# Evacuation of the feature-major matmul accumulator in `mm_feat`: which engine reads which half of PSUM

A Trainium2 kernel in Tile, reviewed for correctness before it was run.

## The reference

~~~python
import math
import jax, jax.numpy as jnp
from jax import lax
import numpy as np
D_MODEL = 1024
BATCH = 1
SEQ = 256
DEPTH = 2
MEM_LEN = 256
CHUNK = 64
Q_BLOCK = 128
ROPE_THETA = 10000.0
EPS = 1e-6
NEG_BIG = -1e30
DIFF_HEADS = 8
DIFF_HD = 64
DIFF_VD = 2 * DIFF_HD
DIFF_W = DIFF_HEADS * DIFF_VD
LRU_W = D_MODEL
LRU_BLOCKS = 8
LRU_BW = LRU_W // LRU_BLOCKS
CONV_W = 4
RG_C = 8.0
XATTN_HEADS = 4
XATTN_HD = D_MODEL // XATTN_HEADS
XATTN_W = XATTN_HEADS * XATTN_HD
N_BRANCH = 3
D_FF = 4 * D_MODEL
IN_SPLITS = (
    2 * DIFF_HEADS * DIFF_HD,
    2 * DIFF_HEADS * DIFF_HD,
    DIFF_W,
    LRU_W,
    LRU_W,
    XATTN_W,
    N_BRANCH * D_MODEL,
)
N_IN = sum(IN_SPLITS)
kernel_name = 'hybrid_diffattn_rglru_memxattn_gated'
def rms_norm(x, g):
    xf = x.astype(jnp.float32)
    y = xf * lax.rsqrt(jnp.mean(xf * xf, axis=-1, keepdims=True) + EPS)
    return (y * g.astype(jnp.float32)).astype(x.dtype)
def in_projection(h, w):
    outs = []
    start = 0
    for n in IN_SPLITS:
        outs.append(h @ w[:, start:start + n])
        start += n
    return outs
def rope_tables(seq_len):
    half = DIFF_HD // 2
    pos = jnp.arange(seq_len, dtype=jnp.float32)
    inv = 1.0 / (ROPE_THETA ** (jnp.arange(half, dtype=jnp.float32) / half))
    ang = pos[:, None] * inv[None, :]
    return jnp.cos(ang), jnp.sin(ang)
def apply_rope(t, cos, sin):
    half = DIFF_HD // 2
    c = cos[:, None, None, :]
    s = sin[:, None, None, :]
    tf = t.astype(jnp.float32)
    t1, t2 = tf[..., :half], tf[..., half:]
    return jnp.concatenate([t1 * c - t2 * s, t2 * c + t1 * s], axis=-1).astype(t.dtype)
def diff_attention(q, k, v, lam, subln_g, lam_init):
    B, S = q.shape[0], q.shape[1]
    nq = S // Q_BLOCK
    scale = DIFF_HD ** -0.5
    qt = q.transpose(3, 0, 2, 1, 4)
    kt = k.transpose(3, 0, 2, 1, 4)
    k1, k2 = kt[0], kt[1]
    vt = v.transpose(0, 2, 1, 3)
    qblocks = qt.reshape(2, B, DIFF_HEADS, nq, Q_BLOCK, DIFF_HD).transpose(3, 0, 1, 2, 4, 5)
    key_chunk = jnp.arange(S) // CHUNK
    def block(args):
        qb, idx = args
        q_chunk = (idx * Q_BLOCK + jnp.arange(Q_BLOCK)) // CHUNK
        mask = key_chunk[None, :] <= q_chunk[:, None]
        s1 = jnp.einsum('bhqd,bhkd->bhqk', qb[0], k1).astype(jnp.float32) * scale
        s2 = jnp.einsum('bhqd,bhkd->bhqk', qb[1], k2).astype(jnp.float32) * scale
        p1 = jax.nn.softmax(jnp.where(mask, s1, NEG_BIG), axis=-1)
        p2 = jax.nn.softmax(jnp.where(mask, s2, NEG_BIG), axis=-1)
        p = p1 - lam * p2
        return jnp.einsum('bhqk,bhkv->bhqv', p.astype(vt.dtype), vt)
    out = lax.map(block, (qblocks, jnp.arange(nq)))
    out = out.transpose(1, 0, 3, 2, 4).reshape(B, S, DIFF_HEADS, DIFF_VD)
    out = rms_norm(out, subln_g) * (1.0 - lam_init)
    return out.reshape(B, S, DIFF_W)
def causal_conv(x, w, b):
    S = x.shape[1]
    xp = jnp.pad(x, ((0, 0), (CONV_W - 1, 0), (0, 0)))
    y = xp[:, 0:S] * w[0]
    for t in range(1, CONV_W):
        y = y + xp[:, t:t + S] * w[t]
    return y + b
def rg_lru(x, wa, ba, wi, bi, lam):
    B, S, W = x.shape
    xf = x.astype(jnp.float32)
    xb = xf.reshape(B, S, LRU_BLOCKS, LRU_BW)
    r = jax.nn.sigmoid(jnp.einsum('bsnc,ncd->bsnd', xb, wa.astype(jnp.float32)).reshape(B, S, W)
                       + ba.astype(jnp.float32))
    i = jax.nn.sigmoid(jnp.einsum('bsnc,ncd->bsnd', xb, wi.astype(jnp.float32)).reshape(B, S, W)
                       + bi.astype(jnp.float32))
    log_a = -RG_C * r * jax.nn.softplus(-lam.astype(jnp.float32))
    a = jnp.exp(log_a)
    u = jnp.sqrt(-jnp.expm1(2.0 * log_a)) * (i * xf)
    def combine(left, right):
        a_l, u_l = left
        a_r, u_r = right
        return a_l * a_r, a_r * u_l + u_r
    _, hs = lax.associative_scan(combine, (a, u), axis=1)
    return hs.astype(x.dtype)
def memory_attention(zq, mem, g_mem, w_kv):
    B, S = zq.shape[0], zq.shape[1]
    M = mem.shape[1]
    q = zq.reshape(B, S, XATTN_HEADS, XATTN_HD)
    kv = (rms_norm(mem, g_mem) @ w_kv).reshape(B, M, 2, XATTN_HEADS, XATTN_HD)
    s = jnp.einsum('bshd,bmhd->bhsm', q, kv[:, :, 0]).astype(jnp.float32) * (XATTN_HD ** -0.5)
    p = jax.nn.softmax(s, axis=-1)
    o = jnp.einsum('bhsm,bmhd->bshd', p.astype(q.dtype), kv[:, :, 1])
    return o.reshape(B, S, XATTN_W)
def setup_inputs(seed: int = 0) -> dict:
    key = jax.random.key(seed)
    ks = iter(jax.random.split(key, 40))
    f32 = jnp.float32
    def nrm(shape, scale):
        return jax.random.normal(next(ks), shape, f32) * scale
    def gain(shape):
        return 1.0 + 0.05 * jax.random.normal(next(ks), shape, f32)
    x = jax.random.normal(next(ks), (BATCH, SEQ, D_MODEL), f32)
    mem = jax.random.normal(next(ks), (BATCH, MEM_LEN, D_MODEL), f32)
    u = jax.random.uniform(next(ks), (DEPTH, LRU_W), f32, minval=0.9, maxval=0.999)
    a0 = u ** (1.0 / RG_C)
    rg_lambda = jnp.log(a0) - jnp.log1p(-a0)
    return {
        'x': x,
        'mem': mem,
        'norm_mix_pre': gain((DEPTH, D_MODEL)),
        'norm_mix_post': gain((DEPTH, D_MODEL)),
        'norm_mlp_pre': gain((DEPTH, D_MODEL)),
        'norm_mlp_post': gain((DEPTH, D_MODEL)),
        'norm_mem': gain((DEPTH, D_MODEL)),
        'w_in': nrm((DEPTH, D_MODEL, N_IN), D_MODEL ** -0.5),
        'b_gate': nrm((DEPTH, N_BRANCH, D_MODEL), 0.1),
        'lambda_q1': nrm((DEPTH, DIFF_HD), 0.1),
        'lambda_k1': nrm((DEPTH, DIFF_HD), 0.1),
        'lambda_q2': nrm((DEPTH, DIFF_HD), 0.1),
        'lambda_k2': nrm((DEPTH, DIFF_HD), 0.1),
        'diff_subln': gain((DEPTH, DIFF_VD)),
        'conv_w': nrm((DEPTH, CONV_W, LRU_W), CONV_W ** -0.5),
        'conv_b': nrm((DEPTH, LRU_W), 0.02),
        'rg_wa': nrm((DEPTH, LRU_BLOCKS, LRU_BW, LRU_BW), LRU_BW ** -0.5),
        'rg_ba': nrm((DEPTH, LRU_W), 0.1),
        'rg_wi': nrm((DEPTH, LRU_BLOCKS, LRU_BW, LRU_BW), LRU_BW ** -0.5),
        'rg_bi': nrm((DEPTH, LRU_W), 0.1),
        'rg_lambda': rg_lambda,
        'w_kv_mem': nrm((DEPTH, D_MODEL, 2 * XATTN_W), D_MODEL ** -0.5),
        'w_proj_attn': nrm((DEPTH, DIFF_W, D_MODEL), DIFF_W ** -0.5),
        'w_proj_lru': nrm((DEPTH, LRU_W, D_MODEL), LRU_W ** -0.5),
        'w_proj_mem': nrm((DEPTH, XATTN_W, D_MODEL), XATTN_W ** -0.5),
        'w_out': nrm((DEPTH, D_MODEL, D_MODEL), D_MODEL ** -0.5),
        'w_mlp_up': nrm((DEPTH, D_MODEL, D_FF), D_MODEL ** -0.5),
        'w_mlp_down': nrm((DEPTH, D_FF, D_MODEL), D_FF ** -0.5),
    }
def reference(x, mem, norm_mix_pre, norm_mix_post, norm_mlp_pre, norm_mlp_post, norm_mem,
              w_in, b_gate, lambda_q1, lambda_k1, lambda_q2, lambda_k2, diff_subln,
              conv_w, conv_b, rg_wa, rg_ba, rg_wi, rg_bi, rg_lambda, w_kv_mem,
              w_proj_attn, w_proj_lru, w_proj_mem, w_out, w_mlp_up, w_mlp_down):
    B, S, _ = x.shape
    cos, sin = rope_tables(S)
    for l in range(DEPTH):
        h = rms_norm(x, norm_mix_pre[l])
        zq, zk, zv, zx, zy, zxq, zg = in_projection(h, w_in[l])
        q = apply_rope(zq.reshape(B, S, DIFF_HEADS, 2, DIFF_HD), cos, sin)
        k = apply_rope(zk.reshape(B, S, DIFF_HEADS, 2, DIFF_HD), cos, sin)
        v = zv.reshape(B, S, DIFF_HEADS, DIFF_VD)
        lam_init = 0.8 - 0.6 * math.exp(-0.3 * l)
        lam = (jnp.exp(jnp.sum(lambda_q1[l].astype(jnp.float32) * lambda_k1[l].astype(jnp.float32)))
               - jnp.exp(jnp.sum(lambda_q2[l].astype(jnp.float32) * lambda_k2[l].astype(jnp.float32)))
               + lam_init)
        y_attn = diff_attention(q, k, v, lam, diff_subln[l], lam_init)
        xc = causal_conv(zx, conv_w[l], conv_b[l])
        y_lru = rg_lru(xc, rg_wa[l], rg_ba[l], rg_wi[l], rg_bi[l], rg_lambda[l]) * jax.nn.gelu(zy)
        y_mem = memory_attention(zxq, mem, norm_mem[l], w_kv_mem[l])
        gates = jax.nn.sigmoid(zg.reshape(B, S, N_BRANCH, D_MODEL) + b_gate[l])
        merged = (gates[:, :, 0] * (y_attn @ w_proj_attn[l])
                  + gates[:, :, 1] * (y_lru @ w_proj_lru[l])
                  + gates[:, :, 2] * (y_mem @ w_proj_mem[l]))
        x = x + rms_norm(merged @ w_out[l], norm_mix_post[l])
        h = rms_norm(x, norm_mlp_pre[l])
        a = jax.nn.relu(h @ w_mlp_up[l])
        x = x + rms_norm((a * a) @ w_mlp_down[l], norm_mlp_post[l])
    return x
_drawn_inputs = setup_inputs
def setup_inputs(seed=0):
    import zlib
    import numpy as np
    out = dict(_drawn_inputs(seed))
    spreads = {}
    factors = {'norm_mem': 6.607,
     'lambda_k1': 13.75,
     'rg_ba': 28.264,
     'rg_bi': 13.903,
     'diff_subln': 5.463,
     'conv_b': 4.204,
     'lambda_q2': 8.0,
     'lambda_k2': 8.0,
     'rg_wa': 2.879}
    for name, (base, spread) in spreads.items():
        noise = np.random.default_rng([zlib.crc32(name.encode()), seed]).standard_normal(out[name].shape)
        drawn = base * np.exp(spread * noise) if base else spread * noise
        out[name] = __import__('jax').numpy.asarray(drawn.astype(out[name].dtype))
    for name, factor in factors.items():
        out[name] = (out[name] * factor).astype(out[name].dtype)
    return out
~~~

## The kernel before

This version passed the check below.

~~~python
import math
from contextlib import ExitStack, nullcontext
import concourse.bass as bass
import concourse.tile as tile
from concourse import mybir
from concourse._compat import with_exitstack
from concourse.masks import make_identity
F32 = mybir.dt.float32
F32R = mybir.dt.float32r
I32 = mybir.dt.int32
AF = mybir.ActivationFunctionType
ALU = mybir.AluOpType
AX = mybir.AxisListType
DEPTH = 2
D = 1024
S = 256
HEADS = 8
XH = 4
EPS = 1e-6
NEG_BIG = -1e30
RG_C = 8.0
P_MIX, P_MLP, P_MEM, P_CONV, P_CB, P_BA, P_BI, P_LAM, P_BG = 0, 1, 2, 3, 7, 8, 9, 10, 11
NVEC = 14
AHEAD = 5
def layer_plan(l):
    out = []
    if l == 0:
        out += kv_plan(0)
    out += [("xq", j) for j in range(4)]
    out += [("x", j) for j in range(4)]
    out += [("rg", 0)]
    out += [("y", j) for j in range(4)]
    for nm in "qkv":
        out += [(nm, j) for j in range(4)]
    for b, pj in ((2, "pm"), (1, "pl"), (0, "pa")):
        for j in range(4):
            out += [("g%d" % b, j), (pj, j)]
    out += [("wo", j) for j in range(4)]
    return out
def kv_plan(l):
    return [("mk", j) for j in range(4)] + [("mv", j) for j in range(4)]
def full_plan():
    out = []
    for l in range(DEPTH):
        out += [(l,) + c for c in layer_plan(l)]
        if l + 1 < DEPTH:
            out += [(l + 1,) + c for c in kv_plan(l + 1)[:4]]
        out += [(l, "up", j) for j in range(16)]
        out += [(l, "dn", j) for j in range(16)]
        if l + 1 < DEPTH:
            out += [(l + 1,) + c for c in kv_plan(l + 1)[4:]]
    return out
@with_exitstack
def trunk(ctx, tc, x_in, xt_in, mem_in, memt_in, w_in, par_in, lamv_in, post_in, rope_in, out):
    nc = tc.nc
    act, dve, pe, pool = nc.scalar, nc.vector, nc.tensor, nc.gpsimd
    const = ctx.enter_context(tc.tile_pool(name="const", bufs=1))
    p_raw = ctx.enter_context(tc.tile_pool(name="raw", bufs=3))
    p_hl = ctx.enter_context(tc.tile_pool(name="hl", bufs=5))
    p_pair = ctx.enter_context(tc.tile_pool(name="pair", bufs=6))
    p_tmp = ctx.enter_context(tc.tile_pool(name="tmp", bufs=9))
    p_sm = ctx.enter_context(tc.tile_pool(name="sm", bufs=4))
    ps_acc = ctx.enter_context(tc.tile_pool(name="psacc", bufs=2, space=bass.MemoryType.PSUM))
    ps_sc = ctx.enter_context(tc.tile_pool(name="pssc", bufs=1, space=bass.MemoryType.PSUM))
    ps_at = ctx.enter_context(tc.tile_pool(name="psat", bufs=2, space=bass.MemoryType.PSUM))
    def pair(name):
        return p_pair.tile([128, 4096], F32R, tag="pair", name=name)
    def hi(t):
        return t[:, 0:2048]
    def lo(t):
        return t[:, 2048:4096]
    def hl(t):
        return t.rearrange("p (s k n) -> p s k n", s=2, k=8)
    def duo(name):
        t = p_pair.tile([128, 4096], F32, tag="pair", name=name)
        return t[:, 0:2048], t[:, 2048:4096]
    def a8(name):
        return duo(name)[0]
    def f8(t):
        return t.rearrange("p (k n) -> p k n", k=8)
    def tmp(name, dt=F32):
        return p_tmp.tile([128, 512], dt, tag="tmp", name=name)
    def sm(name, n):
        return p_sm.tile([128, n], F32, tag="sm_" + name, name=name)
    def sc():
        return ps_sc.tile([128, 1024], F32, tag="sc", name="sc")
    def acc():
        return ps_acc.tile([128, 2, 512], F32, tag="acc", name="acc")
    def acc_tok():
        a = acc()
        return [a[:, t, :] for t in range(2)]
    def at():
        return ps_at.tile([128, 512], F32, tag="at", name="at")
    ident = const.tile([128, 128], F32, name="ident")
    make_identity(nc, ident)
    ones = const.tile([128, 128], F32, name="ones")
    dve.memset(ones, 1.0)
    par_all = const.tile([128, DEPTH * NVEC * 8 + DEPTH], F32, name="par")
    nc.sync.dma_start(out=par_all, in_=par_in)
    par = par_all[:, 0:DEPTH * NVEC * 8].rearrange("p (l v k) -> p l v k", l=DEPTH, v=NVEC)
    subln = par_all[:, DEPTH * NVEC * 8:DEPTH * NVEC * 8 + DEPTH]
    rope = const.tile([128, 2, 256], F32, name="rope")
    lamv = tmp("lamv").rearrange("p (l c d) -> p l c d", l=DEPTH, c=4)
    xt = const.tile([128, 2, 1024], F32, name="xt")
    mem_t = {}
    def load_memt(l):
        t = mem_t[l] = a8("mem")
        n = 4 if l == 0 else 1
        for i in range(n):
            sl = slice(i * 2048 // n, (i + 1) * 2048 // n)
            nc.sync.dma_start(out=t[:, sl], in_=memt_in[:, sl])
            yield
    def load_rows(dst, src):
        for i in range(2):
            nc.sync.dma_start(out=dst[:, i, :], in_=src[i * 128:(i + 1) * 128, :])
    plan = full_plan()
    state = {"dma": 0, "split": 0, "use": 0, "side": [], "ahead": AHEAD, "hold": None}
    raw_t, hl_t = {}, {}
    def issue_dma(i):
        if plan[i][1] == "rg":
            t = a8("rgw")
        else:
            t = p_raw.tile([128, 2048], F32, tag="raw", name="raw")
        if i > 0:
            nc.sync.dma_start(out=t, in_=w_in[i])
        raw_t[i] = t
        return t
    def issue_split(u):
        i, half = divmod(u, 2)
        if plan[i][1] == "rg":
            hl_t[u] = raw_t[i]
            return
        r = raw_t[i][:, half * 1024:(half + 1) * 1024]
        h = p_hl.tile([128, 1024], F32R, tag="wh", name="wh")
        l = p_hl.tile([128, 1024], F32R, tag="wl", name="wl")
        for sl in ((slice(0, 512), slice(512, 1024)) if u == 0 else (slice(0, 1024),)):
            act.copy(h[:, sl], r[:, sl])
            with tc.issue_after(state["hold"]) if state["hold"] is not None else nullcontext():
                dve.tensor_tensor(l[:, sl], r[:, sl], h[:, sl].bitcast(F32), op=ALU.subtract)
        hl_t[u] = (h, l)
    def weights(l, name, j, half):
        u = state["use"]
        i = u // 2
        assert plan[i] == (l, name, j) and u % 2 == half, (plan[i], (l, name, j, half))
        while state["dma"] < min(i + 4, len(plan)):
            issue_dma(state["dma"])
            state["dma"] += 1
        while state["split"] < min(u + state["ahead"], 2 * len(plan)):
            issue_split(state["split"])
            state["split"] += 1
        state["use"] += 1
        return hl_t.pop(u)
    def after():
        return tc.issue_after(state["mm"].ins)
    def side(gen, every=1):
        job = {"gen": gen, "every": every, "n": 0}
        state["side"].append(job)
        return job
    def step(job):
        with after():
            try:
                next(job["gen"])
            except StopIteration:
                state["side"].remove(job)
    def tick():
        for job in list(state["side"]):
            job["n"] += 1
            if job["n"] > 0 and job["n"] % job["every"] == 0:
                step(job)
    def flush(job):
        while job in state["side"]:
            step(job)
    def split_to(hi, lo, src, scale=None):
        if scale is None:
            act.copy(hi, src)
            dve.tensor_tensor(lo, src, hi.bitcast(F32), op=ALU.subtract)
        else:
            act.activation(out=hi, in_=src, func=AF.Copy, scale=scale)
            dve.scalar_tensor_tensor(lo, src, scale, hi.bitcast(F32), op0=ALU.mult, op1=ALU.subtract)
    def mm_feat(key, a):
        ps = acc()
        av = hl(a)
        for j in range(2):
            wh, wl = (f8(t) for t in weights(*key, j))
            o = ps[:, j, :]
            for k in range(8):
                pe.matmul(o.rearrange("p (s n) -> p s n", s=2), wh[:, k, :], av[:, :, k, :], start=(k == 0), stop=False)
                state["mm"] = pe.matmul(o[:, 0:256], wl[:, k, :], av[:, 0, k, :], start=False, stop=(k == 7))
            if j == 0:
                tick()
        z = tmp("z")
        dve.tensor_copy(two(z), ps[:, :, 0:256])
        dve.tensor_tensor(two(z), two(z), ps[:, :, 256:512], op=ALU.add)
        return z
    def mm_tok(pss, key, a_of, first, last, apart=False):
        def part(half, t, w):
            wh, wl = (a.rearrange("p (k n) -> p k n", k=2) for a in w)
            sl = slice(t * 128, (t + 1) * 128)
            for k in range(2):
                ah, al = a_of(2 * half + k)
                pe.matmul(pss[t], ah[:, sl], wh[:, k, :], start=(first and half == 0 and k == 0), stop=False)
                pe.matmul(pss[t], ah[:, sl], wl[:, k, :], start=False, stop=False)
                m = pe.matmul(pss[t], al[:, sl], wh[:, k, :], start=False, stop=(last and half == 1 and k == 1))
                state["mm"] = m
        if apart:
            ws = [weights(*key, half) for half in range(2)]
            for t in range(2):
                for half in range(2):
                    part(half, t, ws[half])
            return
        for half in range(2):
            w = weights(*key, half)
            for t in range(2):
                part(half, t, w)
            if half == 0:
                tick()
    def parts(a, k):
        return hl(a)[:, 0, k, :], hl(a)[:, 1, k, :]
    def rsqrt(ss, n, mul):
        v = sm("nv", n)
        dve.tensor_scalar(v, ss, mul, EPS, op0=ALU.mult, op1=ALU.add)
        y = sm("ny", n)
        a = sm("na", n)
        dve.tensor_scalar(y.bitcast(I32), v.bitcast(I32), 1, None, op0=ALU.logical_shift_right)
        dve.tensor_scalar(y.bitcast(I32), y.bitcast(I32), -1, 0x5F3759DF, op0=ALU.mult, op1=ALU.add)
        for _ in range(3):
            dve.tensor_tensor(a, y, y, op=ALU.mult)
            dve.scalar_tensor_tensor(a, a, -0.5, v, op0=ALU.mult, op1=ALU.mult)
            dve.scalar_tensor_tensor(y, a, 1.5, y, op0=ALU.add, op1=ALU.mult)
        return y
    def rsqrt2(v):
        n = v.shape[1]
        y, a = sm("ry", n), sm("ra", n)
        act.activation(out=y, in_=v, func=AF.Sqrt)
        dve.reciprocal(y, y)
        dve.tensor_tensor(a, y, y, op=ALU.mult)
        dve.scalar_tensor_tensor(a, a, -0.5, v, op0=ALU.mult, op1=ALU.mult)
        dve.scalar_tensor_tensor(y, a, 1.5, y, op0=ALU.add, op1=ALU.mult)
        return y
    def transposed(src, gain, a):
        for j in range(4):
            ps = at()
            for i in range(2):
                for t in range(2):
                    f = 2 * j + i
                    pe.transpose(ps[:, i * 256 + t * 128:i * 256 + (t + 1) * 128], src[:, t, f * 128:(f + 1) * 128], ident)
            for i in range(2):
                f = 2 * j + i
                split_to(hl(a)[:, 0, f, :], hl(a)[:, 1, f, :], ps[:, i * 256:(i + 1) * 256], gain[:, f:f + 1])
            yield
    def rms(src, junk):
        ss = sm("ss", 2)
        for t in range(2):
            act.activation(out=junk[:, t, :], in_=src[:, t, :], func=AF.Square, scale=1.0 / 32,
                           accum_out=ss[:, t:t + 1])
        dve.tensor_scalar(ss, ss, EPS, None, op0=ALU.add)
        return rsqrt2(ss)
    def normed(src):
        hat = a8("hat").rearrange("p (t n) -> p t n", t=2)
        r = rms(src, hat)
        dve.tensor_scalar(hat[:, 0, :], src[:, 0, :], r[:, 0:1], None, op0=ALU.mult)
        act.activation(out=hat[:, 1, :], in_=src[:, 1, :], func=AF.Copy, scale=r[:, 1:2])
        return hat
    def row_of(r, row):
        ps = at()
        for t in range(2):
            dg = p_sm.tile([128, 128], F32, tag="diag", name="diag", bufs=1)
            dve.tensor_scalar(dg, ident, r[:, t:t + 1], None, op0=ALU.mult)
            pe.matmul(ps[:, t * 128:(t + 1) * 128], ones, dg, start=True, stop=True)
        act.copy(row, ps[:, 0:256])
    def rows2(row):
        return row.unsqueeze(1).to_broadcast([128, 2, 256])
    def two(ap):
        return ap.rearrange("p (i n) -> p i n", i=2)
    def post_begin(l, which):
        gb, yg = duo("post")
        gb = gb[:, 0:1024]
        act.dma_start(out=gb, in_=post_in[2 * l + which].partition_broadcast(128))
        return gb, sm("ss4", 4), yg.rearrange("p (n t m) -> p n t m", n=2, t=2)
    def post_half(st, n, pss):
        gb, ss4, yg = st
        with tc.high_priority():
            for t in range(2):
                j = tmp("junk")
                act.activation(out=j, in_=pss[t], func=AF.Square, scale=1.0 / 32,
                               accum_out=ss4[:, 2 * n + t:2 * n + t + 1])
                if (n, t) == (1, 1):
                    continue
                dve.tensor_tensor(yg[:, n, t, :], pss[t], gb[:, n * 512:(n + 1) * 512], op=ALU.mult)
            if n == 0:
                act.activation(out=sm("early", 1), in_=ss4[:, 0:1], func=AF.Sqrt)
    def post_end(st, ps):
        gb, ss4, yg = st
        with tc.high_priority():
            for t in range(2):
                ss = sm("ssp", 1)
                dve.scalar_tensor_tensor(ss, ss4[:, t:t + 1], EPS, ss4[:, 2 + t:3 + t], op0=ALU.add, op1=ALU.add)
                r = rsqrt2(ss)
                for n in range(2):
                    sl = slice(n * 512, (n + 1) * 512)
                    if (n, t) == (1, 1):
                        dve.tensor_tensor(yg[:, n, t, :], ps, gb[:, sl], op=ALU.mult)
                    m = dve.scalar_tensor_tensor(xt[:, t, sl], yg[:, n, t, :], r, xt[:, t, sl], op0=ALU.mult,
                                                 op1=ALU.add)
        return m.ins
    npar = DEPTH * 8
    hbi = const.tile([128, DEPTH, 8], F32, name="hbi")
    hbg = const.tile([128, DEPTH, 3, 8], F32, name="hbg")
    csp = const.tile([128, DEPTH, 8], F32, name="csp")
    ncsp = const.tile([128, DEPTH, 8], F32, name="ncsp")
    sgain = const.tile([128, DEPTH], F32, name="sgain")
    lam = const.tile([128, DEPTH], F32, name="lam")
    def params():
        dve.tensor_scalar(hbi, par[:, :, P_BI, :], 0.5, None, op0=ALU.mult)
        dve.tensor_scalar(hbg, par[:, :, P_BG:P_BG + 3, :], 0.5, None, op0=ALU.mult)
        lm = par[:, :, P_LAM, :]
        e = sm("spe", npar).rearrange("p (l k) -> p l k", l=DEPTH)
        s = sm("sps", npar).rearrange("p (l k) -> p l k", l=DEPTH)
        q = sm("spq", npar).rearrange("p (l k) -> p l k", l=DEPTH)
        o = sm("spo", npar).rearrange("p (l k) -> p l k", l=DEPTH)
        act.activation(out=e, in_=lm, func=AF.Abs)
        act.activation(out=e, in_=e, func=AF.Exp, scale=-1.0)
        dve.tensor_scalar(s, e, 2.0, None, op0=ALU.add)
        dve.reciprocal(s, s)
        dve.tensor_tensor(s, s, e, op=ALU.mult)
        dve.tensor_tensor(q, s, s, op=ALU.mult)
        dve.tensor_scalar(o, q, 1.0 / 13, 1.0 / 11, op0=ALU.mult, op1=ALU.add)
        for d in (9, 7, 5, 3, 1):
            dve.tensor_tensor(o, o, q, op=ALU.mult)
            dve.tensor_scalar(o, o, 1.0 / d, None, op0=ALU.add)
        dve.tensor_tensor(o, o, s, op=ALU.mult)
        dve.tensor_scalar(e, lm, -1.0, 0.0, op0=ALU.mult, op1=ALU.max)
        dve.scalar_tensor_tensor(o, o, 2.0, e, op0=ALU.mult, op1=ALU.add)
        dve.tensor_scalar(csp, o, RG_C, None, op0=ALU.mult)
        dve.tensor_scalar(ncsp, o, -RG_C, None, op0=ALU.mult)
        pr = tmp("lampr")[:, 0:DEPTH * 128].rearrange("p (l c d) -> p l c d", l=DEPTH, c=2)
        dve.tensor_tensor(pr, lamv[:, :, 0:2, :], lamv[:, :, 2:4, :], op=ALU.mult)
        sv = sm("lams", DEPTH * 2)
        dve.tensor_reduce(sv, pr.rearrange("p l c d -> p (l c) d"), axis=AX.X, op=ALU.add)
        act.activation(out=sv, in_=sv, func=AF.Exp)
        for l in range(DEPTH):
            li = 0.8 - 0.6 * math.exp(-0.3 * l)
            dve.tensor_tensor(lam[:, l:l + 1], sv[:, 2 * l:2 * l + 1], sv[:, 2 * l + 1:2 * l + 2], op=ALU.subtract)
            dve.tensor_scalar(lam[:, l:l + 1], lam[:, l:l + 1], li, None, op0=ALU.add)
            dve.tensor_scalar(sgain[:, l:l + 1], subln[:, l:l + 1], 1.0 - li, None, op0=ALU.mult)
    kmem, vmem, mhat = {}, {}, {}
    mrow = const.tile([128, 256], F32, name="mrow")
    mr = const.tile([128, 2], F32, name="mr")
    def mem_rms():
        t, j = (a.rearrange("p (t n) -> p t n", t=2) for a in duo("memr"))
        load_rows(t, mem_in)
        dve.tensor_copy(mr, rms(t, j))
    def gained(src, gain, name):
        a = hl(pair(name))
        for f in range(8):
            split_to(a[:, 0, f, :], a[:, 1, f, :], f8(src)[:, f, :], gain[:, f:f + 1])
        return a.rearrange("p s k n -> p (s k n)")
    def mem_gained(l):
        mhat[l] = gained(mem_t.pop(l), par[:, l, P_MEM, :], "mh")
    def mem_keys(l, hook=None):
        ka = pair("ka")
        pend = []
        for j in range(4):
            ps = mm_feat((l, "mk", j), mhat[l])
            pend.append((j, ps))
            if hook:
                hook(j)
            if j > 0:
                for i, p in pend:
                    sl = slice(i * 512, (i + 1) * 512)
                    k = tmp("k")
                    dve.tensor_tensor(two(k), two(p), rows2(mrow), op=ALU.mult)
                    split_to(hi(ka)[:, sl], lo(ka)[:, sl], k)
                pend = []
            tick()
        kmem[l] = ka
    def mem_values(l, hook=None):
        va = pair("vm")
        m = mhat.pop(l)
        for n in range(2):
            pss = acc_tok()
            for c in range(2):
                mm_tok(pss, (l, "mv", 2 * n + c), lambda k: parts(m, 4 * c + k), c == 0, c == 1)
                if hook:
                    hook(2 * n + c)
                if c == 0:
                    tick()
            for t in range(2):
                sl = slice(t * 1024 + n * 512, t * 1024 + (n + 1) * 512)
                split_to(hi(va)[:, sl], lo(va)[:, sl], pss[t], mr[:, t:t + 1])
            tick()
        vmem[l] = va
    def xattn(l, xq, ym):
        q, k_ = hl(xq), hl(kmem.pop(l))
        vm = vmem.pop(l)
        vh, vl = (t.rearrange("p (t n) -> p t n", t=2) for t in (hi(vm), lo(vm)))
        yh, yl = hi(ym), lo(ym)
        es, phs = {}, {}
        def scores(h):
            ps = at()
            for t in range(2):
                o = ps[:, t * 256:(t + 1) * 256]
                ts = slice(t * 128, (t + 1) * 128)
                n = 0
                for k in (2 * h, 2 * h + 1):
                    for a, b in ((0, 0), (0, 1), (1, 0)):
                        pe.matmul(o, q[:, a, k, ts], k_[:, b, k, :], start=(n == 0), stop=(n == 5))
                        n += 1
            nm = sm("xnm", 2)
            dve.tensor_reduce(nm, two(ps), axis=AX.X, op=ALU.max, negate=True)
            e = es[h] = tmp("xe")
            s = sm("xs", 2)
            for t in range(2):
                act.activation(out=e[:, t * 256:(t + 1) * 256], in_=ps[:, t * 256:(t + 1) * 256], func=AF.Exp,
                               bias=nm[:, t:t + 1], accum_out=s[:, t:t + 1])
            r = sm("xr", 2)
            dve.reciprocal(r, s)
            for t in range(2):
                dve.tensor_scalar(e[:, t * 256:(t + 1) * 256], e[:, t * 256:(t + 1) * 256], r[:, t:t + 1], None,
                                  op0=ALU.mult)
        def flip(h):
            e = es.pop(h)
            pt = at()
            for m in range(2):
                for t in range(2):
                    pe.transpose(pt[:, m * 256 + t * 128:m * 256 + (t + 1) * 128],
                                 e[:, t * 256 + m * 128:t * 256 + (m + 1) * 128], ident)
            phs[h] = (tmp("xph", F32R), tmp("xpl", F32R))
            split_to(*phs[h], pt)
        def values(h):
            ph, pl = phs.pop(h)
            po = at()
            for i in range(2):
                o = po[:, i * 256:(i + 1) * 256]
                fs = slice((2 * h + i) * 128, (2 * h + i + 1) * 128)
                n = 0
                for m in range(2):
                    ms = slice(m * 256, (m + 1) * 256)
                    for a, b in ((vh, ph), (vh, pl), (vl, ph)):
                        pe.matmul(o, a[:, m, fs], b[:, ms], start=(n == 0), stop=(n == 5))
                        n += 1
            sl = slice(h * 512, (h + 1) * 512)
            split_to(yh[:, sl], yl[:, sl], po)
        for i in range(XH + 2):
            if i < XH:
                scores(i)
                yield
            if i >= 2:
                values(i - 2)
            if 1 <= i <= XH:
                flip(i - 1)
            yield
    def conv(l, j, ps, xc):
        for i in range(2):
            f = 2 * j + i
            o = f8(xc)[:, f, :]
            z = ps[:, i * 256:(i + 1) * 256]
            cw = [par[:, l, P_CONV + c, f:f + 1] for c in range(4)]
            act.activation(out=o, in_=z, func=AF.Identity, scale=cw[3], bias=par[:, l, P_CB, f:f + 1])
            for c in (2, 1, 0):
                d = 3 - c
                dve.scalar_tensor_tensor(o[:, d:], z[:, 0:S - d], cw[c], o[:, d:], op0=ALU.mult, op1=ALU.add)
    def gelu2(ps, g):
        q = tmp("gq")
        act.activation(out=q, in_=ps, func=AF.Square, scale=math.sqrt(0.044715))
        dve.scalar_tensor_tensor(q, q, 1.0, ps, op0=ALU.add, op1=ALU.mult)
        act.activation(out=q, in_=q, func=AF.Tanh, scale=math.sqrt(2.0 / math.pi))
        dve.scalar_tensor_tensor(g, q, 1.0, ps, op0=ALU.add, op1=ALU.mult)
    def lru(l, xc, rgw, g2, done):
        wv = rgw.rearrange("p (c n d) -> p c n d", c=2, n=8)
        xv = f8(xc)
        av, tv = duo("lru")
        for j in range(4):
            sl = slice(j * 512, (j + 1) * 512)
            ti, xs = tv[:, sl], xc[:, sl]
            def gate(c):
                ps = at()
                for i in range(2):
                    f = 2 * j + i
                    pe.matmul(ps[:, i * 256:(i + 1) * 256], wv[:, c, f, :], xv[:, f, :], start=True, stop=True)
                return ps
            za, zi = gate(0), gate(1)
            for i in range(2):
                f = 2 * j + i
                act.activation(out=f8(tv)[:, f, :], in_=zi[:, i * 256:(i + 1) * 256], func=AF.Tanh, scale=0.5,
                               bias=hbi[:, l, f:f + 1])
            dve.scalar_tensor_tensor(ti, ti, 1.0, xs, op0=ALU.add, op1=ALU.mult)
            for i in range(2):
                f = 2 * j + i
                dve.tensor_scalar(f8(xc)[:, f, :], za[:, i * 256:(i + 1) * 256], par[:, l, P_BA, f:f + 1], -44.0,
                                  op0=ALU.add, op1=ALU.max)
            act.activation(out=xs, in_=xs, func=AF.Exp, scale=-1.0)
            yield
        act.activation(out=xc, in_=xc, func=AF.Ln, bias=1.0)
        yield
        for j in range(4):
            sl = slice(j * 512, (j + 1) * 512)
            a, xs = av[:, sl], xc[:, sl]
            act.activation(out=xs, in_=xs, func=AF.Exp, scale=-1.0)
            e = tmp("lE")
            for i in range(2):
                f = 2 * j + i
                act.activation(out=f8(av)[:, f, :], in_=f8(xc)[:, f, :], func=AF.Exp, scale=ncsp[:, l, f:f + 1])
                act.activation(out=e[:, i * 256:(i + 1) * 256], in_=f8(xc)[:, f, :], func=AF.Tanh,
                               scale=csp[:, l, f:f + 1])
            act.activation(out=xs, in_=a, func=AF.Square)
            dve.scalar_tensor_tensor(xs, xs, 1.0, e, op0=ALU.add, op1=ALU.mult)
            yield
        act.activation(out=xc, in_=xc, func=AF.Sqrt, scale=0.25)
        yield
        for j in range(4):
            sl = slice(j * 512, (j + 1) * 512)
            dve.tensor_tensor(tv[:, sl], tv[:, sl], xc[:, sl], op=ALU.mult)
        dve.memset(f8(av)[:, :, 0:1], 0.0)
        yield
        dve.tensor_tensor_scan(xc, av, tv, 0.0, op0=ALU.mult, op1=ALU.add)
        yield
        ylr = done["y"] = pair("ylr")
        for j in range(4):
            sl = slice(j * 512, (j + 1) * 512)
            dve.scalar_tensor_tensor(xc[:, sl], xc[:, sl], 0.5, g2[:, sl], op0=ALU.mult, op1=ALU.mult)
            split_to(hi(ylr)[:, sl], lo(ylr)[:, sl], xc[:, sl])
            yield
    def rotary(scale, j, ps, r):
        z = two(ps)
        cs, sn = rope[:, 0, :], rope[:, 1, :]
        m1, m2 = tmp("rp1"), tmp("rp2")
        dve.scalar_tensor_tensor(two(m1), z, scale, rows2(cs), op0=ALU.mult, op1=ALU.mult)
        dve.scalar_tensor_tensor(m2[:, 0:256], ps[:, 256:512], -scale, sn, op0=ALU.mult, op1=ALU.mult)
        dve.scalar_tensor_tensor(m2[:, 256:512], ps[:, 0:256], scale, sn, op0=ALU.mult, op1=ALU.mult)
        dve.tensor_tensor(r.rearrange("p (i j n) -> p i j n", i=2, j=4)[:, :, j, :], two(m1), two(m2), op=ALU.add)
    def by_head(r, dst):
        rv = r.rearrange("p (i j n) -> p i j n", i=2, j=4)
        dv = dst.rearrange("p (j s n) -> p j s n", j=4, s=2)
        for hh in range(2):
            for c in range(2):
                for i in range(2):
                    g = 2 * hh + c
                    nc.sync.dma_start(out=dv[64 * c + 32 * i:64 * c + 32 * i + 32, :, hh, :],
                                      in_=rv[32 * g:32 * g + 32, i, :, :])
    def attn(l, qT, kT, va, done):
        qv, kv = f8(qT), f8(kT)
        vv = va.rearrange("p (t n) -> p t n", t=2)
        pbs, pts, os = {}, {}, {}
        def scores(h):
            pbs[h] = []
            ps = sc().rearrange("p (c n) -> p c n", c=2)
            for b in range(2):
                nk = 128 * (b + 1)
                sv = ps[:, :, 128 * b:128 * b + nk]
                for c in range(2):
                    cs = slice(64 * c, 64 * c + 64)
                    pe.matmul(sv[:, c, :], qv[cs, h, b * 128:(b + 1) * 128], kv[cs, h, 0:nk], start=True, stop=True)
            for b in range(2):
                nk = 128 * (b + 1)
                sv = ps[:, :, 128 * b:128 * b + nk]
                dve.memset(sv[0:64, :, nk - 64:nk], NEG_BIG)
                nm = sm("anm", 2)
                dve.tensor_reduce(nm, sv, axis=AX.X, op=ALU.max, negate=True)
                e = tmp("ae")
                ss = sm("as", 2)
                for c in range(2):
                    act.activation(out=e[:, c * nk:(c + 1) * nk], in_=sv[:, c, :], func=AF.Exp, bias=nm[:, c:c + 1],
                                   accum_out=ss[:, c:c + 1])
                r = sm("ar", 2)
                dve.reciprocal(r, ss)
                dve.tensor_scalar(e[:, nk:2 * nk], e[:, nk:2 * nk], r[:, 1:2], lam[:, l:l + 1], op0=ALU.mult,
                                  op1=ALU.mult)
                dve.scalar_tensor_tensor(e[:, 0:nk], e[:, 0:nk], r[:, 0:1], e[:, nk:2 * nk], op0=ALU.mult,
                                         op1=ALU.subtract)
                pbs[h].append(e)
        def flip(h):
            pb = pbs.pop(h)
            pt = at()
            pe.transpose(pt[:, 0:128], pb[0][:, 0:128], ident)
            pe.transpose(pt[:, 128:256], pb[1][:, 0:128], ident)
            pe.transpose(pt[:, 256:384], pb[1][:, 128:256], ident)
            pts[h] = p_tmp.tile([128, 384], F32, tag="pT", name="pT", bufs=6)
            act.copy(pts[h], pt[:, 0:384])
        def values(g, b):
            po = at()
            for i in range(4):
                h = 4 * g + i
                for m in range(b + 1):
                    c0 = 128 * (b + m)
                    pe.matmul(po[:, i * 128:(i + 1) * 128], pts[h][:, c0:c0 + 128], vv[:, m, h * 128:(h + 1) * 128],
                              start=(m == 0), stop=(m == b))
            sq = tmp("asq")
            act.activation(out=sq, in_=po, func=AF.Square)
            ss = sm("ass", 4)
            dve.tensor_reduce(ss, sq.rearrange("p (h d) -> p h d", h=4), axis=AX.X, op=ALU.add)
            r = rsqrt(ss, 4, 1.0 / 128)
            o = os[g, b] = tmp("ao")
            dve.tensor_tensor(o.rearrange("p (h d) -> p h d", h=4), po.rearrange("p (h d) -> p h d", h=4),
                              r.unsqueeze(2).to_broadcast([128, 4, 128]), op=ALU.mult)
        def back(g, b):
            o = os.pop((g, b))
            pt = at()
            for i in range(4):
                pe.transpose(pt[:, i * 128:(i + 1) * 128], o[:, i * 128:(i + 1) * 128], ident)
            if "y" not in done:
                done["y"] = pair("ya")
            y = hl(done["y"])[:, :, 4 * g:4 * g + 4, b * 128:(b + 1) * 128]
            split_to(y[:, 0], y[:, 1],
                     pt.rearrange("p (h t) -> p h t", h=4), sgain[:, l:l + 1])
        for i in range(15):
            if i < HEADS:
                scores(i)
            if 2 <= i <= HEADS + 1:
                flip(i - 2)
            yield
            for g in range(2):
                for b in range(2):
                    if i == 4 * g + 9 + b:
                        back(g, b)
                    if i == 4 * g + 6 + b:
                        values(g, b)
            yield
    ld = load_memt(0)
    w0 = issue_dma(0)
    def load_w0(a, b):
        nc.sync.dma_start(out=w0[:, a:b], in_=w_in[0, :, a:b])
    next(ld)
    load_w0(0, 512)
    next(ld)
    load_w0(512, 1024)
    for _ in ld:
        pass
    load_w0(1024, 2048)
    state["dma"] = 1
    issue_split(0)
    state["split"] = 1
    mem_gained(0)
    def start_rows(j):
        if j == 0:
            mem_rms()
        if j == 1:
            with after():
                row_of(mr, mrow)
    mem_keys(0, start_rows)
    nc.sync.dma_start(out=lamv, in_=lamv_in.partition_broadcast(128))
    nc.sync.dma_start(out=rope, in_=rope_in)
    load_rows(xt, x_in)
    xf, xj = duo("xf")
    nc.sync.dma_start(out=xf, in_=xt_in)
    params()
    xrow = p_sm.tile([128, 256], F32, tag="hrow", name="hrow", bufs=1)
    xr = rms(xt, xj.rearrange("p (t n) -> p t n", t=2))
    hx = pair("hx")
    def start_h(j):
        if j == 1:
            with after():
                row_of(xr, xrow)
            for i in range(4):
                sl = slice(i * 512, (i + 1) * 512)
                dve.tensor_tensor(two(xf[:, sl]), two(xf[:, sl]), rows2(xrow), op=ALU.mult)
            for f in range(8):
                split_to(*parts(hx, f), f8(xf)[:, f, :], par[:, 0, P_MIX, f:f + 1])
    mem_values(0, start_h)
    for l in range(DEPTH):
        if l > 0:
            hat = normed(xt)
            hx = pair("hx")
            job = side(transposed(hat, par[:, l, P_MIX, :], hx))
            job["n"] = -3
            mem_values(l)
            flush(job)
        xq = pair("xq")
        for j in range(4):
            ps = mm_feat((l, "xq", j), hx)
            sl = slice(j * 512, (j + 1) * 512)
            split_to(hi(xq)[:, sl], lo(xq)[:, sl], ps, (D // XH) ** -0.5)
            tick()
        ym = xq
        j_x = side(xattn(l, xq, ym))
        xc, g2 = duo("xcg")
        for j in range(4):
            ps = mm_feat((l, "x", j), hx)
            conv(l, j, ps, xc)
            tick()
        weights(l, "rg", 0, 0)
        rgw = weights(l, "rg", 0, 1)
        ylr = {}
        j_l = side(lru(l, xc, rgw, g2, ylr), 2)
        for j in range(4):
            ps = mm_feat((l, "y", j), hx)
            gelu2(ps, g2[:, j * 512:(j + 1) * 512])
            tick()
        flush(j_x)
        qT, kT = duo("qkT")
        va, mg = duo("vmg")
        rq, rk = duo("rqk")
        for nm, scale, dst, r in (("q", 0.125, qT, rq), ("k", 1.0, kT, rk)):
            for j in range(4):
                ps = mm_feat((l, nm, j), hx)
                rotary(scale, j, ps, r)
                tick()
            by_head(r, dst)
        for n in range(2):
            pss = acc_tok()
            for c in range(2):
                mm_tok(pss, (l, "v", 2 * n + c), lambda k: parts(hx, 4 * c + k), c == 0, c == 1)
                tick()
            for t in range(2):
                act.copy(va[:, t * 1024 + n * 512:t * 1024 + (n + 1) * 512], pss[t])
        ya = {}
        j_a = side(attn(l, qT, kT, va, ya))
        for b, pj, yb in ((2, "pm", {"y": ym}), (1, "pl", ylr), (0, "pa", ya)):
            if b == 1:
                flush(j_l)
            if b == 0:
                mp = pair("mp")
            for j in range(4):
                sl = slice(j * 512, (j + 1) * 512)
                ps = mm_feat((l, "g%d" % b, j), hx)
                th = tmp("th")
                for i in range(2):
                    f = 2 * j + i
                    act.activation(out=th[:, i * 256:(i + 1) * 256], in_=ps[:, i * 256:(i + 1) * 256], func=AF.Tanh,
                                   scale=0.5, bias=hbg[:, l, b, f:f + 1])
                tick()
                if b == 0:
                    flush(j_a)
                ps = mm_feat((l, pj, j), yb["y"])
                if b == 2:
                    dve.scalar_tensor_tensor(mg[:, sl], th, 1.0, ps, op0=ALU.add, op1=ALU.mult)
                else:
                    dve.scalar_tensor_tensor(th, th, 1.0, ps, op0=ALU.add, op1=ALU.mult)
                    dve.tensor_tensor(mg[:, sl], mg[:, sl], th, op=ALU.add)
                if b == 0:
                    split_to(hi(mp)[:, sl], lo(mp)[:, sl], mg[:, sl], 0.5)
                tick()
        if l + 1 < DEPTH:
            for _ in load_memt(l + 1):
                pass
            mem_gained(l + 1)
        st = post_begin(l, 0)
        for n in range(2):
            pss = acc_tok()
            for c in range(2):
                if l + 1 == DEPTH and n == 1 and c == 1:
                    state["ahead"] = 3
                mm_tok(pss, (l, "wo", 2 * n + c), lambda k: parts(mp, 4 * c + k), c == 0, c == 1,
                       n == 1 and c == 1)
            post_half(st, n, pss)
        done = post_end(st, pss[1])
        state["hold"] = done if l + 1 == DEPTH else None
        state["ahead"] = AHEAD
        hx = pair("hx")
        hrow = p_sm.tile([128, 256], F32, tag="hrow", name="hrow", bufs=1)
        job = side(transposed(xt, par[:, l, P_MLP, :], hx))
        if l + 1 == DEPTH:
            with tc.high_priority():
                flush(job)
        hr = rms(xt, a8("xj").rearrange("p (t n) -> p t n", t=2))
        if l + 1 < DEPTH:
            job["n"] = -3
            mem_keys(l + 1)
            flush(job)
        sqs = [pair("sq") for _ in range(4)]
        pend = []
        for j in range(16):
            ps = mm_feat((l, "up", j), hx)
            pend.append((j, ps))
            state["hold"] = None
            if j == 1:
                with after():
                    row_of(hr, hrow)
            if j > 0:
                for i, p in pend:
                    r = tmp("r")
                    dve.scalar_tensor_tensor(two(r), two(p), 0.0, rows2(hrow), op0=ALU.max, op1=ALU.mult)
                    act.activation(out=r, in_=r, func=AF.Square)
                    sl = slice((i % 4) * 512, (i % 4 + 1) * 512)
                    split_to(hi(sqs[i // 4])[:, sl], lo(sqs[i // 4])[:, sl], r)
                pend = []
        st = post_begin(l, 1)
        for n in range(2):
            pss = acc_tok()
            for c in range(8):
                def a_of(k):
                    f = 4 * c + k
                    return parts(sqs[f // 8], f % 8)
                mm_tok(pss, (l, "dn", 8 * n + c), a_of, c == 0, c == 7, n == 1 and c == 7)
            post_half(st, n, pss)
        post_end(st, pss[1])
    for t in range(2):
        for n in range(2):
            sl = slice(n * 512, (n + 1) * 512)
            nc.sync.dma_start(out=out[t * 128:(t + 1) * 128, sl], in_=xt[:, t, sl])
W_IN_COLS = {"q": 0, "k": 1024, "v": 2048, "x": 3072, "y": 4096, "xq": 5120, "g0": 6144, "g1": 7168, "g2": 8192}
def pack(np, inp):
    plan = full_plan()
    w = np.empty((len(plan), 128, 2048), np.float32)
    proj = {"pm": "w_proj_mem", "pl": "w_proj_lru", "pa": "w_proj_attn", "up": "w_mlp_up"}
    tok = {"wo": "w_out", "dn": "w_mlp_down"}
    def feat_chunk(m, c0):
        return m[:, c0:c0 + 256].reshape(8, 128, 2, 128).transpose(1, 2, 0, 3).reshape(128, 2048)
    def feat_rows(m):
        return np.ascontiguousarray(m.T.reshape(8, 128, S).transpose(1, 0, 2).reshape(128, 8 * S))
    def tok_chunk(m, c0, k0):
        return m[k0:k0 + 512, c0:c0 + 512].reshape(4, 128, 512).transpose(1, 0, 2).reshape(128, 2048)
    for i, (l, nm, j) in enumerate(plan):
        if nm == "rg":
            for c, key in enumerate(("rg_wa", "rg_wi")):
                w[i, :, c * 1024:(c + 1) * 1024] = inp[key][l].transpose(1, 0, 2).reshape(128, 1024)
        elif nm == "v":
            w[i] = tok_chunk(inp["w_in"][l], W_IN_COLS[nm] + 512 * (j // 2), 512 * (j % 2))
        elif nm in ("q", "k"):
            c0 = W_IN_COLS[nm] + 256 * j
            halves = inp["w_in"][l][:, c0:c0 + 256].reshape(D, 4, 2, 32).transpose(0, 2, 1, 3).reshape(D, 256)
            w[i] = feat_chunk(halves, 0)
        elif nm in W_IN_COLS:
            w[i] = feat_chunk(inp["w_in"][l], W_IN_COLS[nm] + 256 * j)
        elif nm == "mk":
            w[i] = feat_chunk(inp["w_kv_mem"][l], 256 * j)
        elif nm == "mv":
            w[i] = tok_chunk(inp["w_kv_mem"][l], 1024 + 512 * (j // 2), 512 * (j % 2))
        elif nm in proj:
            w[i] = feat_chunk(inp[proj[nm]][l], 256 * j)
        else:
            m = inp[tok[nm]][l]
            nk = m.shape[0] // 512
            w[i] = tok_chunk(m, 512 * (j // nk), 512 * (j % nk))
    par = np.empty((128, DEPTH * NVEC * 8 + DEPTH), np.float32)
    for l in range(DEPTH):
        vec = [inp["norm_mix_pre"][l], inp["norm_mlp_pre"][l], inp["norm_mem"][l]]
        vec += [inp["conv_w"][l, c] for c in range(4)]
        vec += [inp["conv_b"][l], inp["rg_ba"][l], inp["rg_bi"][l], inp["rg_lambda"][l]]
        vec += [inp["b_gate"][l, b] for b in range(3)]
        for v, a in enumerate(vec):
            c0 = (l * NVEC + v) * 8
            par[:, c0:c0 + 8] = a.reshape(8, 128).T
        par[:, DEPTH * NVEC * 8 + l] = inp["diff_subln"][l]
    lamv = np.stack([np.stack([inp[k][l] for k in ("lambda_q1", "lambda_q2", "lambda_k1", "lambda_k2")])
                     for l in range(DEPTH)]).astype(np.float32)
    post = np.stack([inp[k][l] for l in range(DEPTH) for k in ("norm_mix_post", "norm_mlp_post")])
    pos = np.arange(S, dtype=np.float32)
    inv = (1.0 / (np.float32(10000.0) ** (np.arange(32, dtype=np.float32) / np.float32(32)))).astype(np.float32)
    ang = (pos[:, None] * inv[None, :]).astype(np.float32)
    rope = np.stack([np.tile(np.cos(ang).T, (4, 1)), np.tile(np.sin(ang).T, (4, 1))], 1).astype(np.float32)
    return {
        "x": np.ascontiguousarray(inp["x"][0]),
        "xt": feat_rows(inp["x"][0]),
        "mem": np.ascontiguousarray(inp["mem"][0]),
        "memt": feat_rows(inp["mem"][0]),
        "w": w,
        "par": par,
        "lamv": lamv,
        "post": np.ascontiguousarray(post),
        "rope": np.ascontiguousarray(rope),
    }
def kernel(**inputs):
    import numpy as _np
    import concourse.bacc as _bacc
    import concourse.tile as _tile
    from concourse import mybir as _mybir
    from concourse.bass_utils import run_bass_kernel_spmd as _run
    arrays = pack(_np, {k: _np.asarray(v) for k, v in inputs.items()})
    nc = _bacc.Bacc("TRN2", target_bir_lowering=False, num_devices=1)
    args, feed = [], {}
    for name, a in arrays.items():
        feed["in_" + name] = a
        args.append(nc.dram_tensor("in_" + name, a.shape, _mybir.dt.from_np(a.dtype), kind="ExternalInput").ap())
    args.append(nc.dram_tensor("out_0", (S, D), F32, kind="ExternalOutput").ap())
    with _tile.TileContext(nc) as tc:
        trunk(tc, *args)
    r = _run(nc, [feed], core_ids=[0])
    return r.results[0]["out_0"].reshape(1, S, D)
~~~

## The change

`mm_feat` leaves two partial products side by side in PSUM: columns 0:256 hold the activation's high part times both weight parts, and columns 256:512 hold the activation's low part times the high weights. The change lets ScalarE copy the second group into `z`, after which VectorE adds the first group in place. This takes one of the two PSUM passes off VectorE, which carries much of the elementwise work, and gives it to the engine closer to PSUM. The sum is the same two terms in the other order.

~~~diff
--- before.py
+++ after.py
@@ -188,10 +188,10 @@
                 state["mm"] = pe.matmul(o[:, 0:256], wl[:, k, :], av[:, 0, k, :], start=False, stop=(k == 7))
             if j == 0:
                 tick()
         z = tmp("z")
-        dve.tensor_copy(two(z), ps[:, :, 0:256])
-        dve.tensor_tensor(two(z), two(z), ps[:, :, 256:512], op=ALU.add)
+        act.copy(two(z), ps[:, :, 256:512])
+        dve.tensor_tensor(two(z), two(z), ps[:, :, 0:256], op=ALU.add)
         return z
     def mm_tok(pss, key, a_of, first, last, apart=False):
         def part(half, t, w):
             wh, wl = (a.rearrange("p (k n) -> p k n", k=2) for a in w)
~~~

## The check

The check is the build for the chip, then a run in the instruction-level simulator with its race detector on. The run must end, and the outputs must be finite and agree with the reference within bounds. The ways it can end:

A. it passes
B. a data race: two accesses to the same memory (SBUF, PSUM or DRAM) that nothing orders, a PSUM bank conflict among them
C. a semaphore race: a wait that different increments can meet, or an increment or clear that is not ordered with a wait and can change what the wait sees
D. deadlock or hang: instructions wait on each other for ever, whether the build finds the cycle, the simulator stops, or the run times out
E. NaN or inf turns up in an output or on the way
F. wrong values: finite, but they differ from the reference by more than the check allows
G. a read of memory that was never written or still holds another tile's data, or an access out of bounds
H. the build refuses the kernel: no space, an operand or instruction that the hardware rules do not allow, or a check of the builder such as low-precision accumulation
I. the chip stops the program with an error

## The review, before the run

**PSUM bank hazard, the riskiest place.** `acc()` is `[128, 2, 512]` F32, so each `j` fills one 2 KiB bank.

- Columns 256:512 get their last write from the `wh` matmul at k=7. One more matmul follows in the same bank: `pe.matmul(o[:, 0:256], wl[:, k, :], ...)`.
- The old first read covered 0:256, so it depended on that last matmul by bytes alone. The new first read, `act.copy(two(z), ps[:, :, 256:512])`, shares no byte with it.
- Under byte-level tracking ScalarE could read bank 1 while TensorE still writes it. The Trainium skill's page "PSUM — Partial Sum Buffer" calls that a collision, even at disjoint columns.
- Tile tracks PSUM dependencies per bank within a tensor, so the copy waits for the final `wl` matmul of both banks.
- The passing version already relies on this. In `transposed`, `split_to` for i=0 reads `ps[:, 0:256]` while transposes traced earlier write columns 256:512 of that bank. In `lru`, the first `Tanh` reads half of `zi` while the second gate matmul fills the other half.

**ScalarE against VectorE on one bank.** Both now read the same two banks. The add takes `two(z)` as input and overwrites it, so it must wait for ScalarE's write to finish. The two reads cannot overlap.

**Accumulator reuse.** `ps_acc` has bufs=2 at two banks each. With `ps_sc` (2 banks) and `ps_at` (2 banks) that totals eight banks, as before. The release of an acc tile depends on all its accessors, now one on ScalarE and one on VectorE. The next `start=True` in that slot therefore waits for both.

**`z` slots and deadlock.** `z` comes from tag `tmp`, with nine buffers. Its first write moves to another engine but keeps its place in the code: after the matmuls and before every consumer. The set of live `tmp` tiles at each allocation is the same, including the ones kept in `pend` by `mem_keys` and the `up` loop. First writes of one tag keep code order, so `high_priority` in `post_half` cannot overtake them.

The `hold` edges order VectorE split instructions behind an earlier VectorE instruction, and `after()` orders TensorE instructions. Neither touches the new copy, and every such edge points backward, so no cycle appears.

**Semaphores.** There is no manual semaphore. Tile generates the TensorE→ScalarE, ScalarE→VectorE and slot-release waits.

**Uninitialised reads.** The k=0 `wh` matmul has `start=True` and N=512 through `av[:, :, k, :]`, so 256:512 is written in both banks. The copy fills all 512 columns of `z` before the add.

**Operand legality.**
- The add has one PSUM input and one SBUF input.
- The copy's source is a three-dimensional pattern of two 256-element runs in two banks. The skill's page "Advanced Engine Details and Errata" says one instruction may read several PSUM banks, and VectorE did so with this pattern. It is the first ScalarE read here that spans two banks, so a small build risk remains.
- ScalarE with a three-dimensional pattern already occurs in `back`, through `split_to`.
- The output is fp32 in SBUF, with nothing narrower written to PSUM.

**Activation tables.** `act.copy` already runs throughout between Exp, Tanh, Sqrt and Square, and Copy is filler in every table set. No wrong-set result can follow.

**Numerics.** Before: `ps[0:256] + ps[256:512]`. After: `ps[256:512] + ps[0:256]`. An fp32 copy is exact and fp32 addition commutes, so the results should be bit-identical. Any copy error would land on the small correction term.

**Consumers.** `conv`, `gelu2`, `rotary`, the gate `Tanh` and `split_to` all read `z` after the VectorE add, which is still its last writer.

**Least trust:** the ScalarE read of 256:512 right behind the `wl` k=7 matmul. It is safe only through bank-level tracking.

Chances: A 94%, B 2.5%, C 0.3%, D 1%, E 0.2%, F 0.7%, G 0.3%, H 0.8%, I 0.2%.

Forecast: A.

## The result

The version passed the check. It also gave the right result on a Trainium2 chip.

## An earlier try

An earlier version of this change was refused by the build:

~~~text
AssertionError: tensor_tensor: in0 and in1 cannot both be in PSUM; an instruction reads at most one non-scalar input from PSUM (copy one to SBUF first)
  line 866, in kernel: trunk(tc, *args)
  line 639, in trunk: mem_keys(0, start_rows)
  line 363, in mem_keys: ps = mm_feat((l, "mk", j), mhat[l])
  line 192, in mm_feat: dve.tensor_tensor(two(z), ps[:, :, 0:256], ps[:, :, 256:512], op=ALU.add)
~~~

From that version to this one:

~~~diff
--- before.py
+++ after.py
@@ -189,7 +189,8 @@
             if j == 0:
                 tick()
         z = tmp("z")
-        dve.tensor_tensor(two(z), ps[:, :, 0:256], ps[:, :, 256:512], op=ALU.add)
+        act.copy(two(z), ps[:, :, 256:512])
+        dve.tensor_tensor(two(z), two(z), ps[:, :, 0:256], op=ALU.add)
         return z
     def mm_tok(pss, key, a_of, first, last, apart=False):
         def part(half, t, w):
~~~

## Why

**Two PSUM operands in one instruction.** This is the one place that a run decides. The earlier try added both halves directly with `dve.tensor_tensor(two(z), ps[:, :, 0:256], ps[:, :, 256:512], op=ALU.add)`. The build refused it with "in0 and in1 cannot both be in PSUM", at the first `mm_feat` call of `mem_keys(0, start_rows)`. In the passing version `act.copy(two(z), ps[:, :, 256:512])` moves one half to SBUF first. The add then reads one SBUF input, `two(z)`, and one PSUM input.

**ScalarE against TensorE on one bank.** Each `ps[:, j, :]` is 512 fp32 values, one 2 KiB bank. The copy reads columns 256:512, last written by the `wh` matmul at k=7. The `wl` matmul at k=7 follows and writes columns 0:256 of the same bank. No byte is shared, so a byte comparison would give no wait for that last matmul. Tile serializes any same-bank pair of two engines within a tensor, so the copy waits for it. Manual semaphores taken from byte overlap alone would leave the two free to collide (not run).

**ScalarE against VectorE.** The add reads `z`, which the copy writes. It therefore starts after the copy's write, and so after the copy's PSUM read. Had the copy gone to a tile that the add does not read, only the bank rule would keep the two engines apart (not run).

**ScalarE's queue.** The new copy shares the engine with the weight splits, `act.copy(h[:, sl], r[:, sl])`. With `ahead` at 5, the call `weights(..., 1)` that `mm_feat` makes for unit u traces splits up to u+4, before the matmuls of u and before the copy of `z`. Split u+4 reuses the `wh` slot of u-1 or of an earlier unit, whose matmuls are traced earlier. Split u+5 needs the slot of u, which the matmuls of u release without waiting for the copy. These waits point back in code order. `mm_tok` with `apart=True` calls `weights` twice before its first matmul, so with `ahead` at 5 its split u+4 needs a slot released by matmuls traced after it; that path has no `z` copy and is unchanged from the passing version. The run ended.

**Slots and banks.** `acc` takes two buffers of two banks, `sc` one of two and `at` two of one: eight in all, unchanged. `z` is still one `tmp` tile of nine, first written at the same place in the code.

**Initialisation.** The k=0 `wh` matmul carries `start=True` and covers 512 columns in both banks. The copy fills all 512 columns of `z` before the add reads them. Copying only `ps[:, 0, 256:512]` would leave half of `z` unwritten for the add (not run).

**Numerics.** An fp32 copy is exact and the add only swaps its two terms. Naming the same half in both lines would count one part twice and lose the other (not run).

**Not settled.** No run compares this version bit for bit with the one before it. None leaves out the bank wait, so that explanation rests on the documented behaviour of Tile and on the passing race detector. No timing is shown, so any gain in speed is open.

## On a chip

The version gave the right result on a Trainium2 chip, so values are settled for that run. The Trainium skill's page "PSUM — Partial Sum Buffer" says colliding engines on one bank and quadrant raise an error and mostly return wrong data to readers, so a right result agrees with ordered accesses but does not measure how close the engines come. Whether moving the pass to ScalarE saves time on the chip rests on nothing shown.

## The review in hindsight

The forecast of A was right. The step it trusted least was on the bank: the review saw that the new first read "shares no byte" with the last `wl` matmul. It closed the doubt with bank-level tracking, and with `transposed` and `lru`, where the passing version already reads half of a bank after matmuls to the other half.

It also checked "The add has one PSUM input and one SBUF input", which is the rule on which the earlier try was refused.

One real gap is in the deadlock section. It counts `tmp` slots and the `hold` and `after()` edges, but never places the new ScalarE copy against the weight splits on the same engine, which feed the next matmuls. The code closes it for `mm_feat`: with `ahead` at 5 and five `wh` slots, each split traced there takes a slot whose matmuls are traced before it. Only the unchanged `apart=True` path of `mm_tok` differs, and it holds no `z` copy.

The remaining doubt, a ScalarE read across two banks, proved unfounded: the build accepted it and the run agreed.

## What to carry to other kernels

When a PSUM evacuation is split between engines, count the PSUM tensor inputs of each VectorE instruction; the build refused a `tensor_tensor` with two, and here one was first copied to SBUF. Then find the last writer of the whole bank, not only of the columns read, and name what makes the new reader wait for it. When work moves to an engine that also prepares operands for later matmuls, place the moved instruction among those in code order and check that every wait points back, or that what it waits for does not itself depend on the waiting instruction.
